# Hybrid layer: gated delta-rule scan, context attention and a gated feed-forward

A Trainium2 kernel in Tile, and a series of changes to it. Each change is traced through the code, then its result is given.

The kernel splits FP32 operands into F32R high and low parts and sums three TensorE matmuls for such a product, with ScalarE, VectorE and GpSimd doing the pointwise work. After the modulation and the attention keys, values and queries are built, the main loop solves and scans four pairs of heads. `weave` advances the generator `fill`, which supplies projections, between the steps of that loop. While `pinned[0]` is true, `Ordered` keeps TensorE instructions in program order; other ready work may be reordered, and each tag's `bufs` slots bound what is live. The output projection and the feed-forward follow, with the result stored by DMA.

## The kernel

This version passes the check below. Parts that the changes do not touch are left out, as marked.

~~~python
from contextlib import ExitStack
import concourse.bass as bass
import concourse.tile as tile
from concourse import mybir
F32 = mybir.dt.float32
F32R = mybir.dt.float32r
AF = mybir.ActivationFunctionType
ALU = mybir.AluOpType
AX = mybir.AxisListType
PSUM = bass.MemoryType.PSUM
DRAM = bass.MemoryType.DRAM
P = 128
D = 1024
KT = 8
NL = 512
NCX = 256
NA = NL + NCX
DFF = 2816
NFF = DFF // P
EPS = 1e-6
HD = 128
NH = 8
NP = 4
BIG = 1e30
NG, NX = 4, 1
NRM = "dve"
SOLVE = 2500000
POPS = (1, 3, 5, 7)
CHUNK, WK, W0, W1, RI, RS, RO = 1, 24, 66, 0, 3.0, 2.8, 2.0
RI0 = 2.4
NB = 6 - NX
POOLW = 0
KV = 10
GN = ''
FKS = '4466'
ORD = 'd4 g0 x0 x1 x2 x3 m0 x4 x5 x6 x7 x8 x9 x10 x11 y0 g1 p0 m1 y1 p1 g2 p2 m2 y2 p3 g3 p4 m3 y3 p5 p6 p7'
RK = 1.0
HB = 2
WS = [1.0, 1.0, 1.0]
WY = [2.0, 2.4, 0.8, 0.8, 1.0, 2.4]
TG = 1
WHB = 3
PMB = 1
XV, YV = 4, 0
NS = 2
MPA, MPD, MPO = .25, .14, .25
DA = '203242'
DAT = [(int(DA[i]), int(DA[i + 1])) for i in range(0, len(DA), 2)]
KPIN, LAG, FQ = 1, 3, 0
LPIN = 1
LORD = 'w0 w1 x0 x1 x2 w2 w3 h0 h1 w4 w5 w6 w7'
WB = 6
P0 = 1
GL = 4
UH = 3
OH = 3
D0, D1 = 4, 10
U0, U1 = 2, 5
RW = 10
AKP = 18
SPOOL = [int(c) for c in '123']
AP2 = 7
PIN = 1
RA = .6
F0, F1, F2, F3 = 3, 1, 1, 1
AQ, AK, AM, AR = 24, 10, 32, 10
C_ID, C_ONE, C_MS, C_MI, C_TRI = 0, 128, 256, 512, 768
C_COS, C_SIN, C_END = 1024, 1536, 2048
S_BMOD, S_CW, S_FW, S_FB, S_GNW, S_FNW, S_C, S_END = 0, 48, 120, 252, 296, 297, 305, 321
R_QW, R_QS, R_KW, R_KS, R_A, R_DT, R_C, R_END = 0, 128, 256, 384, 512, 528, 544, 1568
def hybrid_layer_body(tc, x, ctxt, xT, consts, cols, rows, w_mod1, w_mod2, w_av, w_aq, w_cm, w_pa, w_pd, w_out,
                      w_up, w_down, outT, dbg=None):
    nc = tc.nc
    V, A, G, SP = nc.vector, nc.scalar, nc.gpsimd, nc.sync
    pinned = [False]
    class Ordered:
        def matmul(self, *a, **k):
            i = nc.tensor.matmul(*a, **k)
            return tc.keep_in_program_order(i) if pinned[0] else i
        def transpose(self, *a, **k):
            i = nc.tensor.transpose(*a, **k)
            return tc.keep_in_program_order(i) if pinned[0] else i
    T = Ordered()
# ... lines 84 to 92 left out
    def tt(out, a, b, op, eng=None):
        (eng or V).tensor_tensor(out=out, in0=a, in1=b, op=op)
    def ts(out, a, s1, op0, s2=None, op1=None, eng=None):
        if op1 is None:
            (eng or V).tensor_scalar(out=out, in0=a, scalar1=s1, scalar2=None, op0=op0)
        else:
            (eng or V).tensor_scalar(out=out, in0=a, scalar1=s1, scalar2=s2, op0=op0, op1=op1)
    def stt(out, a, s, b, op0, op1):
        V.scalar_tensor_tensor(out=out, in0=a, scalar=s, in1=b, op0=op0, op1=op1)
    def act(out, a, f=AF.Copy, **kw):
        A.activation(out, a, f, **kw)
    def split(hi, lo, src):
        act(hi, src)
        tt(lo, src, hi, ALU.subtract)
    def mm3(ps, wh, wl, xh, xl, k, n):
        T.matmul(ps, wh, xh, start=(k == 0), stop=False)
        T.matmul(ps, wh, xl, start=False, stop=False)
        T.matmul(ps, wl, xh, start=False, stop=(k == n - 1))
    def mm(ps, a, b, start=True, stop=True):
        T.matmul(ps, a, b, start=start, stop=stop)
    with es:
        cp = es.enter_context(tc.tile_pool(name="cp", bufs=1))
        dp = es.enter_context(tc.tile_pool(name="dp", bufs=1, space=DRAM))
        ws = es.enter_context(tc.tile_pool(name="ws", bufs=2))
        ps_es = ExitStack()
        mmp = ps_es.enter_context(tc.tile_pool(name="mmp", bufs=2, space=PSUM, side="right", reuse_waits="tile"))
        xps = ps_es.enter_context(tc.tile_pool(name="xps", bufs=NX, space=PSUM, side="right", reuse_waits="tile"))
        def first():
            return tc.high_priority(offset=2000000)
        def sooner():
            return tc.high_priority(offset=3000000)
        def solver():
            return tc.high_priority(offset=SOLVE)
        def early():
            return tc.high_priority(offset=1000000)
        cr = es.enter_context(tc.tile_pool(name="cr", bufs=1, side="right"))
        cst = cr.tile([P, C_TRI], F32, name="cst")
# ... lines 130 to 135 left out
        cpad = cp.tile([P, S_END + 128], F32, name="col")
# ... lines 137 to 139 left out
        for o in (8, 32):
            ts(col[:, S_BMOD + o:S_BMOD + o + 8], col[:, S_BMOD + o:S_BMOD + o + 8], 1.0, ALU.add)
        mhalf = cp.tile([P, 32], F32, name="mhalf")
        V.memset(mhalf, -0.5)
        half6 = cpad[:, S_END:S_END + 6]
        G.memset(half6, 0.5)
        epss = {v: cpad[:, S_END + 6 + i:S_END + 7 + i] for i, v in enumerate((1.0, 4.0, 512.0))}
        for v, t in epss.items():
            G.memset(t, v * EPS)
        mod = cr.tile([P, 48], F32, name="mod")
        modc = cp.tile([P, 16], F32, name="modc")
# ... lines 151 to 154 left out
        def two(pool, k, by, name):
            t = pool.tile([P, 2 * k * NL + 64], F32R, align_bytes=512, name=name)
            return [t[:, by // 4 + i * k * NL:by // 4 + (i + 1) * k * NL].rearrange("p (k n) -> p k n", n=NL) for i in range(2)]
        def transpose(out, in_):
            T.transpose(out, in_, ident)
        def mbank():
            return mmp.tile([P, 512], F32, name="mb", tag="mm")
        def m2bank():
            return mmp2.tile([P, 512], F32, name="mc", tag="mc")
        def xbank():
            return xps.tile([P, 4, P], F32, name="xb", tag="x")
        flat = lambda t: t.rearrange("p a b -> p (a b)")
        def load_w(src, nk=KT, pool=None, bufs=OH, n=None):
            raw = ws.tile([P, 1024], F32, name="wraw", tag="wraw", bufs=2)
            hi = (pool or ws).tile([P, 1024], F32R, name="whi", tag="whi", bufs=bufs if pool else 3)
            lo = (pool or ws).tile([P, 1024], F32R, name="wlo", tag="wlo", bufs=bufs if pool else 3)
            n = n or nk * P
            with first() if pool is None else ExitStack():
                SP.dma_start(raw[:, 0:n], src)
                act(hi[:, 0:n], raw[:, 0:n])
                tt(lo[:, 0:n], raw[:, 0:n], hi[:, 0:n], ALU.subtract, G if pinned[0] and POOLW else V)
            return hi, lo
# ... lines 177 to 181 left out
        tdr = [dp.tile([P, NL], F32, name=f"tdr{i}") for i in range(2 * KT)]
        gdr = [dp.tile([P, NL], F32, name=f"gdr{i}") for i in range(NH)]
        gamdr = dp.tile([96, P], F32, name="gamdr")
        kTd = [dp.tile([P, NA], F32, name=f"kTd{i}") for i in range(NH)]
        qTd = [dp.tile([P, NL], F32, name=f"qTd{i}") for i in range(NH)]
        ktd = [dp.tile([P, NA], F32, name=f"ktd{i}") for i in range(NH)]
        vtd = [dp.tile([P, NA], F32, name=f"vtd{i}") for i in range(NH)]
        szd = [dp.tile([P, NL], F32, name=f"szd{i}") for i in range(NH)]
        atd = [dp.tile([P, NL], F32, name=f"atd{i}") for i in range(NH)]
        beta = cr.tile([P, 96], F32, name="beta")
        gam = cr.tile([P, 96], F32, name="gam")
        ngam = cp.tile([P, 96], F32, name="ngam")
        eg = cp.tile([P, 96], F32, name="eg")
        kdec = cp.tile([P, 96], F32, name="kdec")
        hks = [(cp if i else cr).tile([P, 6], F32, name=f"hk{i}") for i in range(NH)]
        glast = cp.tile([P, 96], F32, name="glast")
        qsc = [cp.tile([P, 8], F32, name=f"qsc{i}") for i in range(4)]
        rkk = [cp.tile([P, 6], F32, name=f"rkk{i}") for i in range(NH)]
        rkq = [cp.tile([P, 4], F32, name=f"rkq{i}") for i in range(NH)]
        hx_es = ExitStack()
        hxp = hx_es.enter_context(tc.tile_pool(name="hxp", bufs=1, side="right"))
        hxH = hxp.tile([P, KT, NL], F32R, name="hxH")
        hxL = Pairs()
        hx_pair = lambda dt: hxp.tile([P, 2, NL], dt, name="hxL", tag="hxL", bufs=KT // 2)
        st_es = ExitStack()
        stp = st_es.enter_context(tc.tile_pool(name="stp", bufs=1, side="right", reuse_waits="tile"))
        hc_es = ExitStack()
        hcp = hc_es.enter_context(tc.tile_pool(name="hcp", bufs=1, side="right"))
        hcH = hcp.tile([P, KT, NCX], F32R, name="hcH")
        hcL = Pairs()
        hc_pair = lambda dt: hcp.tile([P, 2, NCX], dt, name="hcL", tag="hcL", bufs=KT // 2)
        def cbuf():
            return stp.tile([P, NA], F32, name="co", tag="co", bufs=3)
# ... lines 215 to 235 left out
        def conv_proj(tile_idx, out, with_ctx):
# ... lines 237 to 239 left out
            t1 = stp.tile([P, NA], F32, name="t1", tag="t1", bufs=2)
# ... lines 241 to 245 left out
        def tokens(h, part, src):
            n = 4 if part == 0 else 6
            if part != 2:
                kss = stp.tile([P, 6], F32, name="gkss", tag="gkss", bufs=2)
            if part != 0:
                o = cbuf()
            def piece(c0, m):
                pb = xbank()
                for i in range(m):
                    transpose(pb[:, i, :], src[:, (c0 + i) * P:(c0 + i + 1) * P])
                with first():
                    if part == 1:
                        act(o[:, c0 * P:(c0 + m) * P], flat(pb)[:, 0:m * P])
                    if part != 2:
                        for i in range(m):
                            act(pb[:, i, :], pb[:, i, :], AF.Square, accum_out=kss[:, c0 + i:c0 + i + 1])
                    if part == 2:
                        for i in range(c0, c0 + m):
                            act(o[:, i * P:(i + 1) * P], pb[:, i - c0, :], AF.Copy, scale=hks[h][:, i:i + 1])
            def finish():
                with first():
                    if part != 0:
                        SP.dma_start((None, ktd, vtd)[part][h], o)
                    if part != 2:
                        rr, q = (rkq, rkk)[part][h], (128.0, 1.0)[part]
                        act(rr, kss[:, 0:n], AF.Identity, scale=q, bias=epss[4 * q])
                        tt(rr, rr, mhalf[:, 0:n], ALU.pow, G)
                    if part == 1:
                        act(hks[h], kss[:, 0:n], AF.Identity, scale=0.25, bias=epss[1.0])
                        tt(hks[h], hks[h], half6, ALU.pow, G)
            piece(0, 4)
            if part == 0:
                finish()
            else:
# ... lines 280 to 283 left out
        def flush(n=99):
            while late and n:
                late.pop(0)[1]()
                n -= 1
        def head_proj(h, part):
            o = cbuf()
            yield from conv_proj(8 * part + h, o, part != 0)
            head_out(h, part, o)
        def head_out(h, part, o):
            if part != 2:
                SP.dma_start((qTd, kTd)[part][h], o[:, 0:(NL if part == 0 else NA)])
            defer(lambda: tokens(h, part, o), (AQ, age[0], age[0])[part])
        def z_proj(h):
            ps = mbank()
            yield from gemm_steps(ps, load_w(w_cm[24 + h]), hxH, hxL)
            with first():
                tz = stp.tile([P, 512], F32, name="tz", tag="t1", bufs=2)
# ... lines 301 to 304 left out
        def gate_proj(c, pool=None):
            ps = mbank()
            yield from gemm_steps(ps, load_w(w_cm[32 + c]), hxH, hxL)
            with first():
                o = pool.tile([P, NL], F32, name="go", tag="gt", bufs=2) if pool else cbuf()
                act(o[:, 0:NL], ps, AF.Tanh, scale=0.5)
                SP.dma_start(tdr[c], o[:, 0:NL])
        def late_mods():
            cw = lmp[0].tile([P, D], F32, name="cw")
            ms = lmp[0].tile([P, 32], F32, name="ms")
            def row():
                return lmp[0].tile([P, D], F32, name="wl", tag="wl", bufs=2)
            SP.dma_start(cw, rows[R_C:R_END].partition_broadcast(P))
            th = row()
            act(th, cw, AF.Tanh, scale=0.5)
            stt(cw, th, 1.0, cw, ALU.add, ALU.mult)
            yield
            for j in range(32):
                wl = row()
                SP.dma_start(wl, w_mod2[j])
                tc.keep_in_program_order(V.scalar_tensor_tensor(out=wl, in0=wl, scalar=0.5, in1=cw, op0=ALU.mult, op1=ALU.mult,
                                                                accum_out=ms[:, j:j + 1]))
                if j % 8 == 7:
                    tt(mod[:, 9 + j:17 + j], ms[:, j - 7:j + 1], col[:, S_BMOD + 9 + j:S_BMOD + 17 + j], ALU.add)
                yield
        lm_es, lmp, mods, mcount = ExitStack(), [], late_mods(), [0.0]
        def more_mods(rate):
            mcount[0] += rate
            while mcount[0] >= 1:
                mcount[0] -= 1
                next(mods, None)
        order = [(h + i % 2, part) for h in range(0, NH, 2) for i, part in enumerate((1, 1, 2, 2))]
        def projections(i0, i1):
            for i in range(i0, i1):
                yield from head_proj(*order[i])
        tb_es = ExitStack()
        tbp = tb_es.enter_context(tc.tile_pool(name="tbp", bufs=1, side="right"))
        tabs = tbp.tile([P, 2, 512], F32, name="tabs")
        wrow = tbp.tile([P, 512], F32, name="wrow")
        m1_es = ExitStack()
        with m1_es:
            m1 = m1_es.enter_context(tc.tile_pool(name="m1", bufs=1))
            mps = m1_es.enter_context(tc.tile_pool(name="mps", bufs=NB, space=PSUM))
# ... lines 348 to 354 left out
            for op in LORD.split():
                i = int(op[1])
                with sooner():
                    if op[0] == "w":
                        wms.append(m1.tile([P, 4, 512], F32, name="wm", tag="in", bufs=WB))
                        ordered_load(wms[i], w_mod1[i // 2, i % 2])
                    elif op[0] == "h":
                        h, part = order[i]
                        raw = ws.tile([P, 1024], F32, name="wraw", tag="wraw", bufs=2)
                        ordered_load(raw, w_cm[8 * part + h])
                    else:
                        xs.append(m1.tile([P, 2, D], F32, name="xs", tag="in", bufs=WB))
                        ordered_load(xs[i], x[:, 2 * i - 2:2 * i, :] if i else ctxt)
                if op[0] == "h":
                    with first():
                        hi, lo = (m1.tile([P, 1024], F32R, name=n, tag=n, bufs=NS) for n in ("whi", "wlo"))
# ... lines 371 to 376 left out
            cs = m1.tile([P, 16], F32, name="cs")
# ... lines 378 to 380 left out
            cs4 = m1.tile([P, KT, 4], F32R, name="cs4")
            split(cs4[:, :, 0:2], cs4[:, :, 2:4], cs.rearrange("p (k two) -> p k two", two=2))
            ss = m1.tile([P, 6], F32, name="ss")
            rs = m1.tile([P, 6], F32, name="rs")
# ... lines 385 to 393 left out
            def gemv(nb, k0=0, k1=KT):
                if k0 == 0:
                    mpm[nb] = mps.tile([P, 512], F32, name="pm", tag="pm", bufs=PMB)[0:4]
                ps = mpm[nb]
                for k in range(k0, k1):
# ... lines 399 to 402 left out
                    if j == 0:
                        wmh = m1.tile([P, 2, 512], F32R, name="wmh", tag="wmh", bufs=WHB)
                        wml = m1.tile([P, 2, 512], F32R, name="wml", tag="wml", bufs=WHB)
# ... lines 406 to 409 left out
                if k1 == KT:
                    mrows[nb] = m1.tile([4, 512], F32, name="mrow", tag="mrow", bufs=2)
                    act(mrows[nb], ps)
            def mod_cols(nb, mrow):
# ... lines 414 to 418 left out
                for j, md in enumerate((mod, modc)):
                    tt(m2(md, 0)[:, :, ks], p4[:, :, :, j], m2(col, S_BMOD)[:, :, ks], ALU.add)
                    tt(m2(md, 0)[:, :, ks], p4[:, :, :, 2 + j], m2(md, 0)[:, :, ks], ALU.add)
            sides = ((hxH, hxL, mod, hx_pair), (hcH, hcL, modc, hc_pair))
            stash = [[pair(F32) for _ in range(KT // 2)] for pair in (hx_pair, hc_pair)]
            def x_cols(j):
                i, kp = j // 4, j % 4
                dst = stash[1][kp] if i == 0 else stash[0][kp][:, :, 256 * i - 256:256 * i]
                pt = mps.tile([P, 2, 256], F32, name="pt", tag="pt", bufs=NB - PMB - NS)
# ... lines 428 to 434 left out
            def modulate(kp):
                for (hh, hl, md, pair), st in zip(sides, stash):
                    n = hh.shape[2]
                    hfs = []
                    for a in range(2):
                        k = 2 * kp + a
                        hf = m1.tile([P, n], F32, name="hf", tag="hf%d" % n, bufs=HB)
# ... lines 442 to 451 left out
            def early_proj(k):
                if not hps:
                    for _ in range(NS):
                        hps.append((mbank(), mps.tile([P, NCX], F32, name="pc", tag="pc", bufs=NS)))
# ... lines 456 to 462 left out
            def warm(n):
                pz = mps.tile([P, 512], F32, name="pt", tag="pt", bufs=NB - PMB - NS)
# ... lines 465 to 490 left out
            for (h, part), (ps, pc) in zip(order[:NS], hps):
                o = cbuf()
                t1 = stp.tile([P, NA], F32, name="t1", tag="t1", bufs=2)
# ... lines 494 to 500 left out
        def decays(g1):
            rowt = g1.tile([P, 32], F32, name="rowt")
            SP.dma_start(rowt, rows[R_A:R_C].partition_broadcast(P))
            trt = g1.tile([P, 2, P], F32, name="trt")
            SP.dma_start(flat(trt), consts[:, C_TRI:C_COS])
            tri = (trt[:, 0, :], trt[:, 1, :])
            psc = g1.tile([P, 6, 32], F32, name="psc")
            yield psc
            da = g1.tile([P, 96], F32, name="da")
            e1 = g1.tile([P, 96], F32, name="e1")
            s1 = g1.tile([P, 96], F32, name="s1")
            s2 = g1.tile([P, 96], F32, name="s2")
            pl = g1.tile([P, 96], F32, name="pl")
# ... lines 514 to 551 left out
            gsb = g1.tile([96, P], F32, name="gsb")
# ... lines 553 to 555 left out
        ap_ = at_es.enter_context(tc.tile_pool(name="ap", bufs=1))
        KH = ap_.tile([P, 2, NA], F32R, name="KH")
        KL = ap_.tile([P, 2, NA], F32R, name="KL")
        VH = ap_.tile([P, 6, 256], F32R, name="VH")
        VL = ap_.tile([P, 6, 256], F32R, name="VL")
        QH = [ap_.tile([P, 2, NL], F32R, name=f"QH{i}") for i in range(4)]
        QL = [ap_.tile([P, 2, NL], F32R, name=f"QL{i}") for i in range(4)]
        kv_es = ExitStack()
        with kv_es:
            kvp = kv_es.enter_context(tc.tile_pool(name="kvp", bufs=1, reuse_waits="tile"))
            kps = kv_es.enter_context(tc.tile_pool(name="kps", bufs=1, space=PSUM, reuse_waits="tile"))
            qA = kvp.tile([P, 512], F32, name="qA")
            qB = kvp.tile([P, 512], F32, name="qB")
            kA = kvp.tile([P, 512], F32, name="kA")
            kB = kvp.tile([P, 512], F32, name="kB")
# ... lines 571 to 581 left out
            def columns(blk, t, qt):
                pt = kps.tile([P, 2, P], F32, name="pt", tag="pt", bufs=2)
                for j in range(2):
                    transpose(pt[:, j, :], qt[:, j * 128:j * 128 + 128])
                ts_ = slice(t * P, t * P + P)
                hi, lo = (KH, KL) if blk == 0 else (QH[blk - 2], QL[blk - 2])
                split(hi[:, :, ts_], lo[:, :, ts_], pt)
            pend, dec = [], decays(kvp)
            pinned[0] = KPIN
            psc = next(dec)
            for blk in range(6):
                if blk == 1:
# ... lines 594 to 597 left out
                for t in range(6 if blk < 2 else 4):
                    pq = kps.tile([P, 288], F32, name="pq", tag="pq", bufs=NB - 2)[:, 0:wn]
# ... lines 600 to 602 left out
                    for k in range(KT):
                        hi, lo = w2[k // wk]
                        wsl = slice((k % wk) * wn, (k % wk) * wn + wn)
                        T.matmul(pq, xh[:, k, sl], hi[:, wsl], start=(k == 0), stop=False)
                        T.matmul(pq, xl[:, k, sl], hi[:, wsl], start=False, stop=False)
                        T.matmul(pq, xh[:, k, sl], lo[:, wsl], start=False, stop=(k == KT - 1))
                    if len(pend) >= LAG:
                        columns(*pend.pop(0))
                    if (blk, t) in DAT:
                        next(dec, None)
                    if blk == 1:
                        split(VH[:, t, :], VL[:, t, :], pq[:, 0:256])
                        V.tensor_copy(psc[:, t, :], pq[:, 256:288])
                        continue
                    qt = kvp.tile([P, 256], F32, name="qt", tag="qt", bufs=LAG + 1)
                    tmp = kvp.tile([P, 256], F32, name="qtmp", tag="qtmp", bufs=2)
                    if blk == 0:
                        ss = kvp.tile([P, 2], F32, name="kss", tag="kss", bufs=2)
                        rk = kvp.tile([P, 2], F32, name="rk", tag="rk", bufs=2)
# ... lines 622 to 642 left out
            for i in range(FQ):
                next(fillA, None)
            while pend:
                columns(*pend.pop(0))
            pinned[0] = False
        tb_es.close()
        with at_es:
            at2 = at_es.enter_context(tc.tile_pool(name="at2", bufs=1, reuse_waits="tile"))
            aps = at_es.enter_context(tc.tile_pool(name="aps", bufs=1, space=PSUM, reuse_waits="tile"))
            def scores(h, t):
                sl = slice(t * P, t * P + P)
                pS = aps.tile([P, 1024], F32, name="pS", tag="pS")
                for (c0, n) in ((0, 512), (512, 256)):
                    o, kh, kl = pS[:, c0:c0 + n], KH[:, h // 4, c0:c0 + n], KL[:, h // 4, c0:c0 + n]
                    T.matmul(o, QH[h // 2][:, h % 2, sl], kh, start=True, stop=False)
                    T.matmul(o, QH[h // 2][:, h % 2, sl], kl, start=False, stop=False)
                    T.matmul(o, QL[h // 2][:, h % 2, sl], kh, start=False, stop=True)
                return pS
            def abank():
                return aps.tile([P, 512], F32, name="ab", tag="ab", bufs=NB - 2)
            hold = {}
            def norm(pm, r):
                if NRM == "act":
                    act(pm, pm, AF.Copy, scale=r)
                else:
                    ts(pm, pm, r, ALU.mult, eng=G if NRM == "pool" else V)
            def probs(h, t, pm):
                if t == 0:
                    hold["ao"] = at2.tile([P, NL], F32, name="ao", tag="ao", bufs=2)
                if t % 2 == 0:
                    hold["PH"] = at2.tile([P, 6, 256], F32R, name="PH", tag="PH", bufs=2)
                    hold["PL"] = at2.tile([P, 6, 256], F32R, name="PL", tag="PL", bufs=2)
# ... lines 675 to 692 left out
            def softmax(h, t, pS):
                mx = at2.tile([P, 4], F32, name="mx", tag="mx", bufs=4)
                pm = at2.tile([P, NA], F32, name="pm", tag="pm", bufs=3)
# ... lines 696 to 704 left out
            def attend():
                U = 4 * NH
# ... lines 707 to 709 left out
                for u in range(U + 2):
# ... lines 711 to 715 left out
                    nxt = None
                    if 0 < u <= U:
                        nxt = probs(*at(u - 1), pms.pop(u - 1))
                    yield F2
                    if pv is not None:
# ... lines 721 to 732 left out
        gq = ge.enter_context(tc.tile_pool(name="gq", bufs=1, reuse_waits="tile"))
        gps = ge.enter_context(tc.tile_pool(name="gps", bufs=NG, space=PSUM))
        gks = ge.enter_context(tc.tile_pool(name="gks", bufs=1, space=PSUM))
        with early():
            Y1 = gq.tile([P, 12, 32], F32, name="Y1")
            Y2 = [gq.tile([P, 6, 64], F32, name=f"Y2_{hh}") for hh in range(2)]
            TTm = gq.tile([P, 2, 12, P], F32, name="TTm")
            Tm = gq.tile([P, 12, 64], F32, name="Tm")
            for t in (TTm, Tm):
                G.memset(t, 0.0)
            gwh = gq.tile([P, 1], F32, name="gwh")
            ts(gwh, col[:, S_GNW:S_GNW + 1], 0.5, ALU.mult)
        def pbank():
            return gps.tile([P, 4, P], F32, name="pb", tag="pb")
        rqh = lambda p, hh: rkq[2 * p + hh]
        def gdn_prep(p, eng=G):
            kT = gq.tile([P, 2, NA], F32, name="kT", align_bytes=2048, tag="kT", bufs=2)
            for hh in range(2):
                SP.dma_start(kT[:, hh, :], kTd[2 * p + hh])
            g = gq.tile([P, 32], F32, name="g", tag="g", bufs=2)
            gT = gq.tile([P, 32], F32, name="gT", tag="gT", bufs=2)
# ... lines 754 to 761 left out
            NN = gq.tile([P, 12, P], F32, name="NN", align_bytes=2048, tag="NN", bufs=2)
            for hh in range(2):
                u = slice(6 * hh, 6 * hh + 6)
                Gb = gq.tile([P, 6, P], F32, name="Gb", tag="Gb", bufs=1)
                for d, D in ((0, NN[:, u, :]), (1, Gb)):
                    r0 = d * 48 + p * 12 + hh * 6
                    SP.dma_start(D.rearrange("p a b -> p (a b)"),
# ... lines 769 to 774 left out
        def gdn_solve(pre, eng):
            kT, gT, NN = pre
            for hh in range(2):
                for (c0, n) in ((0, 4), (4, 2)):
                    pb = gks.tile([P, 4, P], F32, name="pk", tag="pk")
                    for i in range(n):
                        sl = slice((c0 + i) * P, (c0 + i + 1) * P)
                        mm(pb[:, i, :], kT[:, hh, sl], kT[:, hh, sl])
                    u = slice(hh * 6 + c0, hh * 6 + c0 + n)
                    with sooner():
                        tt(NN[:, u, :], NN[:, u, :], pb[:, 0:n, :], ALU.mult)
                    yield
            with solver():
                q4 = lambda nm: gq.tile([P, 32, 32], F32, name=nm, align_bytes=2048, tag="q4", bufs=3)
                C = q4("C")
                for b in range(4):
                    sb = slice(32 * b, 32 * b + 32)
                    V.transpose(C[sb, :, 12:24].rearrange("p j u -> p u j"), NN[sb, :, sb])
                    act(C[sb, :, 0:12], NN[sb, :, sb].rearrange("p u j -> p j u"))
                G.memset(C[:, :, 24:32], 0.0)
                X = q4("X")
                V.transpose(flat(X), flat(C))
                tt(X, X, gT.unsqueeze(2).to_broadcast([P, 32, 32]), ALU.mult)
                R = q4("R")
                G.memset(R, 0.0)
                G.memset(flat(R)[:, 0:1024:33], 1.0)
                if True:
                    for j in range(31):
                        m, n = 31 - j, j + 1
                        prod = gq.tile([P, 272], F32, name="prod", tag="prod")
                        pv = prod[:, 0:m * n].rearrange("p (i k) -> p i k", k=n)
                        tt(pv, X[:, j, j + 1:32].unsqueeze(2).to_broadcast([P, m, n]),
                           R[:, j:j + 1, 0:n].to_broadcast([P, m, n]), ALU.mult, eng)
                        tt(R[:, j + 1:32, 0:n], R[:, j + 1:32, 0:n], pv, ALU.add, eng)
            pre.append(R)
        def gdn_solved(pre, keep, part=None):
            put = tc.keep_in_program_order if keep else lambda i: i
            with solver():
                if part != 1:
                    kT, gT, NN, R = pre
                    put(V.tensor_tensor(out=R, in0=R, in1=gT.unsqueeze(2).to_broadcast([P, 32, 32]), op=ALU.mult))
                if part != 0:
                    R = pre.pop()
                    pre += [gq.tile([P, 32, 32], F32, name=nm, align_bytes=2048, tag="q4", bufs=3) for nm in ("o_tr", "o_nt")]
                    for o, r in zip(pre[3:], (R, R.rearrange("p i k -> p k i"))):
                        put(V.transpose(o.rearrange("p u s -> p s u"), r))
        def gdn_inv(p, pre):
            kT, gT, NN, o_tr, o_nt = pre
            w3 = lambda t, c: flat(t)[:, 0:384].rearrange("p (u c) -> p u c", c=c)
            q = lambda a: slice(32 * a, 32 * a + 32)
            AB = ((0, 0, 1), (1, 1, 0), (0, 2, 3), (1, 3, 2))
            TOP = ((0, 1), (3, 2))
            HV = ((slice(0, 64), slice(64, 128)), (slice(64, 128), slice(0, 64)))
            us = (slice(0, 12), slice(12, 24))
            TT, TN = (o_tr, o_nt), (o_nt, o_tr)
            pys = [w3(pbank(), 32) for _ in AB]
            for u in range(12):
                for (d, a, b), py in zip(AB, pys):
                    mm(py[q(a), u, :], NN[q(b), u, q(a)], TT[d][q(b), 12 * d + u, :])
            with sooner():
                for i, ((d, a, b), py) in enumerate(zip(AB, pys)):
                    (V.tensor_copy if i % 2 else act)(Y1[q(a)], py[q(a)])
                for d, b in ((0, 2), (0, 3), (1, 0), (1, 1), (0, 0), (0, 1), (1, 2), (1, 3)):
                    G.tensor_copy(TTm[q(b), d, :, q(b)], TT[d][q(b), us[d], :])
                for d, b in ((0, 0), (0, 1), (1, 2), (1, 3)):
                    act(Tm[q(b), :, 32 * (b % 2):32 * (b % 2) + 32], TN[d][q(b), us[d], :])
            yield WY[0]
            pzs = [w3(pbank(), 32) for _ in AB]
            for u in range(12):
                for (d, e, f), pz in zip(AB, pzs):
                    mm(pz[q(e), u, :], TN[d][q(e), 12 * d + u, :], Y1[q(e), u, :])
            with sooner():
                for (d, e, f), pz in zip(AB, pzs):
                    (act if e % 2 else V.tensor_copy)(TTm[q(e), d, :, q(f)], pz[q(e)])
                for d in range(2):
                    a, b = TOP[d]
                    V.transpose(Tm[q(b), :, 32 * (a % 2):32 * (a % 2) + 32], TTm[q(a), d, :, q(b)])
            yield WY[1]
            for hh in range(2):
                pys = [w3(pbank(), 64) for _ in range(2)]
                for u in range(6):
                    for d in range(2):
                        sA, sB = HV[d]
                        mm(pys[d][sA, u, :], NN[sB, hh * 6 + u, sA], TTm[sB, d, hh * 6 + u, sB])
                with sooner():
                    for d in range(2):
                        sA, sB = HV[d]
                        (V.tensor_copy if d else act)(Y2[hh][sA], pys[d][sA])
                yield WY[2 + hh]
            for hh in range(2):
                pzs = [w3(pbank(), 64) for _ in range(2)]
                for u in range(6):
                    for d in range(2):
                        sA, sB = HV[d]
                        mm(pzs[d][sA, u, :], Tm[sA, hh * 6 + u, :], Y2[hh][sA, u, :])
                with sooner():
                    for d in range(2):
                        sA, sB = HV[d]
                        act(TTm[sA, d, hh * 6:hh * 6 + 6, sB], pzs[d][sA])
                yield WY[4 + hh]
        def gdn_load(p):
            qT = gpool[0].tile([P, 2, NL], F32, name="qT", tag="qT", bufs=1)
            ktok = gpool[0].tile([P, 12, P], F32, name="ktok", tag="ktok")
            vtok = gpool[0].tile([P, 12, P], F32, name="vtok", tag="vtok")
# ... lines 879 to 884 left out
        def gdn_scan(p, pre, seqs, nxt):
            kT = pre[0]
            qT, ktok, vtok = seqs
            S = [None, None]
# ... lines 889 to 891 left out
            def decay_mask(c):
                M2 = gpool[0].tile([P, 2, 2, P], F32, name="M2", tag="M2", bufs=4)
# ... lines 894 to 901 left out
            def intra(c):
                M2 = masks[c]
                pb = gks.tile([P, 4, P], F32, name="pqk", tag="pk")
# ... lines 905 to 911 left out
            for st in range(6):
                lat = st >= 2
                if st == 2:
                    oacc = gpool[0].tile([P, 2, 4, P], F32, name="oacc", tag="oacc")
# ... lines 916 to 924 left out
                for d in range(2):
                    c = seq[d][st]
                    if S[d] is not None:
                        r = gpool[0].tile([P, 2, P], F32, name="r", tag="r", bufs=2)
# ... lines 929 to 941 left out
                for d in range(2):
                    c = seq[d][st]
                    if st < 5:
                        dk = gpool[0].tile([P, 2, P], F32, name="dk", tag="dk", bufs=2)
# ... lines 946 to 949 left out
                    if lat:
                        dl = gpool[0].tile([P, 2, P], F32, name="dl", tag="dl", bufs=6)
# ... lines 952 to 955 left out
                    if st < 5:
# ... lines 957 to 959 left out
                        Sn = gpool[0].tile([P, 2, P], F32, name="S", tag="S", bufs=4)
# ... lines 961 to 982 left out
                if st >= 4:
                    for d in range(2):
                        c = seq[d][st]
                        PT = PTs[c]
# ... lines 987 to 992 left out
        def gdn_out(p):
            oacc = hold[p]
            oss = gpool[0].tile([P, 8], F32, name="oss", tag="oss", bufs=2)
            for i in range(8):
                junk = gpool[0].tile([P, 2, P], F32, name="gjunk", tag="dk", bufs=2)[:, 0, :]
                act(junk, oacc[:, i // 4, i % 4, :], AF.Square, accum_out=oss[:, i:i + 1])
            f = gpool[0].tile([P, 8], F32, name="f", tag="f", bufs=2)
# ... lines 1000 to 1008 left out
            for hh in range(2):
                sz = gpool[0].tile([P, NL], F32, name="sz", tag="sz", bufs=2)
# ... lines 1011 to 1021 left out
        def gsplit(h):
            if h % 2 == 0:
                if h < 4:
                    ts_ = [gq.tile([P, 32, 32], F32R, name="g_s", align_bytes=2048, tag="q4", bufs=3) for _ in range(2 if h == 0 else 1)]
                    if h == 2:
                        ts_.append(gq.tile([P, 12, P], F32R, name="g_n", align_bytes=2048, tag="NN", bufs=2))
                elif h == 4:
                    ts_ = [gq.tile([P, 12, P], F32R, name="g_n", align_bytes=2048, tag="NN", bufs=2),
                           gq.tile([P, 2, NA], F32R, name="g_k", align_bytes=2048, tag="kT", bufs=2)]
                else:
                    ts_ = [gq.tile([P, 2, NA], F32R, name="g_k", align_bytes=2048, tag="kT", bufs=2)]
                    ls = [gpool[0].tile([P, 2, 2, P], F32R, name="g_m", tag="M2", bufs=4) for _ in range(2)]
# ... lines 1034 to 1039 left out
        def gdn_reload():
            yield from gdn_out(2)
            for h in range(4):
                sz = gpool[0].tile([P, NL], F32, name="sz", tag="sz", bufs=2)
# ... lines 1044 to 1053 left out
        def filler():
            age[0] = AKP
            yield from projections(KV, 16)
            hc_es.close()
            gpool.append(ge.enter_context(tc.tile_pool(name="gp", bufs=1, reuse_waits="tile")))
            for h in range(NH):
                yield from head_proj(h, 0)
                ready.append(h)
# ... lines 1062 to 1068 left out
            atA = pas_es.enter_context(tc.tile_pool(name="atA", bufs=1, reuse_waits="tile"))
            atn = [None] * NH
            def load_at(pool, h0):
                if h0:
                    H, L = two(pool, 4, 192, "at4")
                else:
                    t = pool.tile([P, 8, NL], F32R, align_bytes=2048, name="at0")
                    H, L = t[:, 0:4], t[:, 4:8]
                for i in range(4):
                    gt = atA.tile([P, NL], F32, name="gt", tag="gt", bufs=2)
# ... lines 1079 to 1085 left out
            lmp.append(lm_es.enter_context(tc.tile_pool(name="lm", bufs=1, side="right", reuse_waits="tile")))
            next(mods)
            atB = pas_es.enter_context(tc.tile_pool(name="atB", bufs=1, side="right", reuse_waits="tile"))
            load_at(atB, 4)
            def finish_pa(c, pa):
                ga = atA.tile([P, 512], F32, name="ga", tag="gt", bufs=2)
# ... lines 1092 to 1100 left out
            yp = y_es.enter_context(tc.tile_pool(name="yp", bufs=1, side="right", reuse_waits="tile"))
            yt.extend(two(yp, KT, 192, "y2"))
            def finish_pd(c, pd):
                yH, yL = yt
                gd = yp.tile([P, 512], F32, name="gd", tag="gd", bufs=2)
                SP.dma_start(gd, tdr[KT + c])
                ga = yp.tile([P, 512], F32, name="ga", tag="ga", bufs=2)
# ... lines 1108 to 1139 left out
        count = [0.0]
        def weave(g, rate):
            for w in g:
                count[0] += rate * (w or 1)
                while count[0] >= 1.0:
                    count[0] -= 1.0
                    next(fill, None)
        def both(a, b):
# ... lines 1148 to 1150 left out
            yield from b
        def wait(n):
            for _ in range(n):
                yield
        hold = {}
        pinned[0] = True
        weave(wait(WK), 1.0)
        weave(gdn_solve(pre, G if 0 in SPOOL else V), RK)
        gdn_solved(pre, False)
        weave(wait(W0), 1.0)
        def stage(p, pre, nxt):
            inv = gdn_inv(p, pre)
            if nxt is not None:
                yield from both(inv, gdn_solve(nxt, G if p + 1 in SPOOL else V))
            else:
                yield from inv
        for p in range(NP):
# ... lines 1168 to 1175 left out
            weave(both(g, out) if p > 0 else g, RS)
            weave(wait(W1), 1.0)
        last = gdn_out(NP - 1)
        next(last)
        weave(wait(RW), 1.0)
        weave(last, RO)
        run(fill)
# ... lines 1183 to 1185 left out
        mmp2 = es.enter_context(tc.tile_pool(name="mmp2", bufs=8, space=PSUM, reuse_waits="tile"))
        x1p = es.enter_context(tc.tile_pool(name="x1p", bufs=1, reuse_waits="tile"))
        x1 = [x1p.tile([P, NL], F32, name=f"x1_{c}") for c in range(KT)]
        for c in range(KT):
            SP.dma_start(x1[c], xT[:, c, :])
        with ExitStack() as fe:
            fs = fe.enter_context(tc.tile_pool(name="fs", bufs=1, reuse_waits="tile"))
            HT = NL // 2
            half = lambda i: slice(i * HT, i * HT + HT)
            acc = [fs.tile([P, HT], F32, name=f"acc{i}") for i in range(2)]
            h2p = fe.enter_context(tc.tile_pool(name="h2p", bufs=1, reuse_waits="tile"))
            h2H, h2L = two(h2p, KT, 192, "h2")
            def add_sq(c, i):
                sq = fs.tile([P, HT], F32, name="sq", tag="sq", bufs=2)
                act(sq, x1[c][:, half(i)], AF.Square)
                if c == 0:
                    V.tensor_copy(acc[i], sq)
                elif c < KT - 1:
                    tt(acc[i], acc[i], sq, ALU.add)
                return sq
            def token_sums(i, last):
# ... lines 1207 to 1210 left out
                rc = fs.tile([P, 2], F32, name="rc", tag="rc", bufs=2)
                rsqrt(rc, pv[:, 0:2], 1.0 / D, EPS)
                return rc
            def token_rows(rc):
                pr = m2bank()[:, 0:HT]
                for t in range(2):
                    dg = fs.tile([P, P], F32, name="dg", tag="dg", bufs=2)
                    ts(dg, ident, rc[:, t:t + 1], ALU.mult)
                    mm(pr[:, t * P:(t + 1) * P], ones, dg)
                return pr
            def normed(i, pr):
                for c in range(KT):
                    t = fs.tile([P, HT], F32, name="t2", tag="t2", bufs=3)
                    stt(t, x1[c][:, half(i)], mod[:, 32 + c:33 + c], pr, ALU.mult, ALU.mult)
                    act(h2H[:, c, half(i)], t, AF.Identity, bias=mod[:, 24 + c:25 + c])
                    stt(h2L[:, c, half(i)], t, mod[:, 24 + c:25 + c], h2H[:, c, half(i)], ALU.add, ALU.subtract)
            def out_proj(c, w, cols):
                po = m2bank()[:, cols]
                for k in range(KT):
                    ks = slice(k * P, k * P + P)
                    mm3(po, w[0][:, ks], w[1][:, ks], yt[0][:, k, cols], yt[1][:, k, cols], k, KT)
                    more_mods(MPO)
                with first():
                    stt(x1[c][:, cols], po, mod[:, 16 + c:17 + c], x1[c][:, cols], ALU.mult, ALU.add)
            oe = ExitStack()
            wop = oe.enter_context(tc.tile_pool(name="wop", bufs=1, side="right", reuse_waits="tile"))
# ... lines 1237 to 1259 left out
            fp = fe.enter_context(tc.tile_pool(name="fp", bufs=1, side="right", reuse_waits="tile"))
            aH, aL = two(fp, NFF, 192, "a2")
            ups = [h * NFF + j for j in range(NFF) for h in range(2)]
            banks = {}
            def up(ci, w, cols, ks=range(KT)):
                if ci not in banks:
                    banks[ci] = m2bank()
                for k in ks:
                    sl = slice(k * P, k * P + P)
                    mm3(banks[ci][:, cols], w[0][:, sl], w[1][:, sl], h2H[:, k, cols], h2L[:, k, cols], k, KT)
            uu = []
            def up_finish(ci):
                ps = banks.pop(ci)
                u = fp.tile([P, NL], F32, name="u", tag="u", bufs=3)
                fw = col[:, S_FW + 3 * ci:S_FW + 3 * ci + 3]
                act(u, ps, AF.Identity, scale=fw[:, 1:2], bias=col[:, S_FB + ci:S_FB + ci + 1])
                stt(u[:, 1:NL], ps[:, 0:NL - 1], fw[:, 0:1], u[:, 1:NL], ALU.mult, ALU.add)
                stt(u[:, 0:NL - 1], ps[:, 1:NL], fw[:, 2:3], u[:, 0:NL - 1], ALU.mult, ALU.add)
                uu.append(u)
                if len(uu) == 2:
                    g_, v_ = uu
                    act(g_, g_, AF.Silu)
                    tt(g_, g_, v_, ALU.mult)
                    j = ci - NFF
                    split(aH[:, j, :], aL[:, j, :], g_)
                    uu.clear()
            ws_ = [load_w(w_up[ci]) for ci in ups[:UH]]
            for i in range(2):
                for k in range(KT):
# ... lines 1289 to 1293 left out
                    if i == 0 and k == U1:
                        with first():
                            normed(1, token_rows(rc))
            for ci in ups[:UH]:
                up_finish(ci)
            for ci in ups[UH:]:
                up(ci, load_w(w_up[ci]), slice(0, NL))
                up_finish(ci)
            pinned[0] = False
            fnw = lambda c: col[:, S_FNW + c:S_FNW + c + 1]
            DK = ((0, 8), (8, 8), (16, 6))
            def down(po, cols, ws_, at=lambda k: None):
                for (k0, n), w in zip(DK, ws_):
                    for k in range(n):
# ... lines 1308 to 1315 left out
            def emit(i, pr):
                h = half(i)
                ot = fs.tile([P, KT, HT], F32, name="ot", tag="ot")
                for j in (KT - 1, *range(KT - 1)):
                    if j == KT - 1:
                        stt(ot[:, j, :], x1[j][:, h], fnw(j), pr, ALU.mult, ALU.mult)
                    else:
                        tt(ot[:, j, :], x1[j][:, h], pr, ALU.mult)
                for (c0, n) in ((KT - 1, 1), (0, 3), (3, 2), (5, 2)):
                    SP.dma_start(outT[c0:c0 + n, :, h].rearrange("c p n -> p c n"), ot[:, c0:c0 + n, :])
# ... lines 1326 to 1347 left out
_OUT = (KT, P, NL)
# ... lines 1349 to 1397 left out
_ORDER = ["x", "ctxt", "xT", "consts", "cols", "rows", "w_mod1", "w_mod2", "w_av", "w_aq", "w_cm", "w_pa", "w_pd",
          "w_out", "w_up", "w_down"]
def kernel(**inputs):
# ... lines 1401 to 1406 left out
    for name in _ORDER:
        arr = arrays[name]
        feed[f"in_{name}_dram"] = arr
        args.append(nc.dram_tensor(f"in_{name}_dram", arr.shape, mybir.dt.from_np(arr.dtype), kind="ExternalInput").ap())
    out = nc.dram_tensor("out_0_dram", _OUT, F32, kind="ExternalOutput").ap()
# ... lines 1412 to 1417 left out
~~~

## The check

Each version is built for the chip and then run in the instruction-level simulator with its race detector on. The run must end, and the outputs must be finite and agree with the reference within bounds. A version can fail by a data race (a PSUM bank conflict among them), a semaphore race, a deadlock, NaN or inf, wrong values, a read of memory that it has not written, or a refusal by the build. The simulator fills memory that was never written with NaN and refuses most reads of bytes that still belong to an earlier tile. Tile gives a tile its slot at its first write; tiles of one tag take their slots in the order in which the code first writes them, while other ready work may be reordered; a deadlock over slots is found when the kernel is built.

## Change 1, to the kernel above

This one passes the check and is taken as given; a later change starts from it.

~~~diff
--- before.py
+++ after.py
@@ -26,7 +26,8 @@
 NRM = "dve"
 SOLVE = 2500000
 POPS = (1, 3, 5, 7)
-CHUNK, WK, W0, W1, RI, RS, RO = 1, 24, 66, 0, 3.0, 2.8, 2.0
+CHUNK, WK, W0, W1, RI, RS, RO = 1, 24, 74, 0, 3.0, 2.8, 2.0
+WC = 8
 RI0 = 2.4
 NB = 6 - NX
 POOLW = 0
@@ -58,7 +59,7 @@
 U0, U1 = 2, 5
 RW = 10
 AKP = 18
-SPOOL = [int(c) for c in '123']
+SPOOL = [int(c) for c in '0123']
 AP2 = 7
 PIN = 1
 RA = .6
@@ -141,9 +142,10 @@
             ts(col[:, S_BMOD + o:S_BMOD + o + 8], col[:, S_BMOD + o:S_BMOD + o + 8], 1.0, ALU.add)
         mhalf = cp.tile([P, 32], F32, name="mhalf")
         V.memset(mhalf, -0.5)
-        half6 = cpad[:, S_END:S_END + 6]
-        G.memset(half6, 0.5)
-        epss = {v: cpad[:, S_END + 6 + i:S_END + 7 + i] for i, v in enumerate((1.0, 4.0, 512.0))}
+        half12 = cpad[:, S_END:S_END + 12]
+        G.memset(half12[:, 0:6], -0.5)
+        G.memset(half12[:, 6:12], 0.5)
+        epss = {v: cpad[:, S_END + 12 + i:S_END + 13 + i] for i, v in enumerate((1.0, 4.0, 512.0))}
         for v, t in epss.items():
             G.memset(t, v * EPS)
         mod = cr.tile([P, 48], F32, name="mod")
@@ -157,7 +159,10 @@
             return [t[:, by // 4 + i * k * NL:by // 4 + (i + 1) * k * NL].rearrange("p (k n) -> p k n", n=NL) for i in range(2)]
         def transpose(out, in_):
             T.transpose(out, in_, ident)
+        spare = []
         def mbank():
+            if spare:
+                return flat(spare[0].tile([P, 4, P], F32, name="pb", tag="pb"))
             return mmp.tile([P, 512], F32, name="mb", tag="mm")
         def m2bank():
             return mmp2.tile([P, 512], F32, name="mc", tag="mc")
@@ -193,10 +198,10 @@
         ngam = cp.tile([P, 96], F32, name="ngam")
         eg = cp.tile([P, 96], F32, name="eg")
         kdec = cp.tile([P, 96], F32, name="kdec")
-        hks = [(cp if i else cr).tile([P, 6], F32, name=f"hk{i}") for i in range(NH)]
+        rks = [cp.tile([P, 12], F32, name=f"rk{i}") for i in range(NH)]
+        rkk, hks = [r[:, 0:6] for r in rks], [r[:, 6:12] for r in rks]
         glast = cp.tile([P, 96], F32, name="glast")
         qsc = [cp.tile([P, 8], F32, name=f"qsc{i}") for i in range(4)]
-        rkk = [cp.tile([P, 6], F32, name=f"rkk{i}") for i in range(NH)]
         rkq = [cp.tile([P, 4], F32, name=f"rkq{i}") for i in range(NH)]
         hx_es = ExitStack()
         hxp = hx_es.enter_context(tc.tile_pool(name="hxp", bufs=1, side="right"))
@@ -269,10 +274,13 @@
                     if part != 2:
                         rr, q = (rkq, rkk)[part][h], (128.0, 1.0)[part]
                         act(rr, kss[:, 0:n], AF.Identity, scale=q, bias=epss[4 * q])
-                        tt(rr, rr, mhalf[:, 0:n], ALU.pow, G)
-                    if part == 1:
-                        act(hks[h], kss[:, 0:n], AF.Identity, scale=0.25, bias=epss[1.0])
-                        tt(hks[h], hks[h], half6, ALU.pow, G)
+                        if part == 1:
+                            act(hks[h], kss[:, 0:n], AF.Identity, scale=0.25, bias=epss[1.0])
+                        with sooner():
+                            if part == 1:
+                                tt(rks[h], rks[h], half12, ALU.pow, G)
+                            else:
+                                tt(rr, rr, mhalf[:, 0:n], ALU.pow, G)
             piece(0, 4)
             if part == 0:
                 finish()
@@ -762,7 +770,8 @@
             NN = gq.tile([P, 12, P], F32, name="NN", align_bytes=2048, tag="NN", bufs=2)
             for hh in range(2):
                 u = slice(6 * hh, 6 * hh + 6)
-                Gb = gq.tile([P, 6, P], F32, name="Gb", tag="Gb", bufs=1)
+                Gb = (gq.tile([P, 6, P], F32, name="Gb", tag="Gb", bufs=1) if p else
+                      flat(gq.tile([P, 32, 32], F32, name="Gq", align_bytes=2048, tag="q4", bufs=3))[:, 0:768].rearrange("p (a b) -> p a b", b=P))
                 for d, D in ((0, NN[:, u, :]), (1, Gb)):
                     r0 = d * 48 + p * 12 + hh * 6
                     SP.dma_start(D.rearrange("p a b -> p (a b)"),
@@ -1053,6 +1062,7 @@
         gpool, ready = [], []
         def filler():
             age[0] = AKP
+            spare.append(gps)
             yield from projections(KV, 16)
             hc_es.close()
             gpool.append(ge.enter_context(tc.tile_pool(name="gp", bufs=1, reuse_waits="tile")))
@@ -1156,8 +1166,14 @@
         pinned[0] = True
         weave(wait(WK), 1.0)
         weave(gdn_solve(pre, G if 0 in SPOOL else V), RK)
-        gdn_solved(pre, False)
-        weave(wait(W0), 1.0)
+        msk = gq.tile([P, 2, P], F32, name="msk")
+        tc.keep_in_program_order(G.tensor_copy(out=msk, in_=cst[:, C_MI:C_MI + 256].rearrange("p (a b) -> p a b", b=P)))
+        msk_i = (msk[:, 0, :], msk[:, 1, :])
+        weave(wait(W0 - WC), 1.0)
+        spare.clear()
+        weave(wait(WC), 1.0)
+        gdn_solved(pre, True)
+        weave(wait(WC), 1.0)
         def stage(p, pre, nxt):
             inv = gdn_inv(p, pre)
             if nxt is not None:
~~~

## Change 2, to the kernel above

~~~diff
--- before.py
+++ after.py
@@ -26,7 +26,8 @@
 NRM = "dve"
 SOLVE = 2500000
 POPS = (1, 3, 5, 7)
-CHUNK, WK, W0, W1, RI, RS, RO = 1, 24, 66, 0, 3.0, 2.8, 2.0
+CHUNK, WK, W0, W1, RI, RS, RO = 1, 24, 74, 0, 3.0, 2.8, 2.0
+WC = 8
 RI0 = 2.4
 NB = 6 - NX
 POOLW = 0
@@ -58,7 +59,7 @@
 U0, U1 = 2, 5
 RW = 10
 AKP = 18
-SPOOL = [int(c) for c in '123']
+SPOOL = [int(c) for c in '0123']
 AP2 = 7
 PIN = 1
 RA = .6
@@ -157,7 +158,10 @@
             return [t[:, by // 4 + i * k * NL:by // 4 + (i + 1) * k * NL].rearrange("p (k n) -> p k n", n=NL) for i in range(2)]
         def transpose(out, in_):
             T.transpose(out, in_, ident)
+        spare = []
         def mbank():
+            if spare:
+                return flat(spare[0].tile([P, 4, P], F32, name="pb", tag="pb"))
             return mmp.tile([P, 512], F32, name="mb", tag="mm")
         def m2bank():
             return mmp2.tile([P, 512], F32, name="mc", tag="mc")
@@ -272,7 +276,8 @@
                         tt(rr, rr, mhalf[:, 0:n], ALU.pow, G)
                     if part == 1:
                         act(hks[h], kss[:, 0:n], AF.Identity, scale=0.25, bias=epss[1.0])
-                        tt(hks[h], hks[h], half6, ALU.pow, G)
+                        with sooner():
+                            tt(hks[h], hks[h], half6, ALU.pow, G)
             piece(0, 4)
             if part == 0:
                 finish()
@@ -1053,6 +1058,7 @@
         gpool, ready = [], []
         def filler():
             age[0] = AKP
+            spare.append(gps)
             yield from projections(KV, 16)
             hc_es.close()
             gpool.append(ge.enter_context(tc.tile_pool(name="gp", bufs=1, reuse_waits="tile")))
@@ -1156,8 +1162,10 @@
         pinned[0] = True
         weave(wait(WK), 1.0)
         weave(gdn_solve(pre, G if 0 in SPOOL else V), RK)
+        weave(wait(W0), 1.0)
         gdn_solved(pre, False)
-        weave(wait(W0), 1.0)
+        weave(wait(WC), 1.0)
+        spare.clear()
         def stage(p, pre, nxt):
             inv = gdn_inv(p, pre)
             if nxt is not None:
~~~

The change moves the first `gdn_solve` to GpSimd, issues `gdn_solved` unpinned after a longer wait, and lets `mbank` take banks from `gps` until `spare.clear()` just before the stages. Two things are to be checked: whether the unpinned VectorE work of `gdn_solved` holds back nothing that `R` depends on, and whether every `pb` slot lent to `mbank` is released before `gdn_inv` needs it.

`gdn_solve` issues the whole chain of `R` before `gdn_solved` is called: `C` and `X` from `NN`, then 31 trips of a product and an add on GpSimd. Each read in the chain is issued before anything that `gdn_solved` writes, and the unpinned VectorE work waits only on earlier instructions. It holds back nothing that `R` needs.

Tag `pb` has `NG` = 4 slots, and `mbank` draws on them while `spare` holds `gps`. `head_proj` yields only inside `conv_proj`, so after the last step of `weave(wait(WC), 1.0)` a projection stands open with its sum in a `pb` bank. `spare.clear()` changes later calls only.

`gdn_inv` opens four more banks in `pys`. At `u = 0` three matmuls take the three free slots; the fourth needs the projection's. That slot is freed after the projection's remaining matmuls, which later fill steps issue, and `pinned[0]` keeps them behind the fourth matmul. Five banks over four slots close the circle: deadlock.

Verdict: it deadlocks.

Result: the version deadlocked.

~~~text
DeadlockException: Deadlock detected!
Tile kT_5910 (needed by I-5911, InstDMACopy from kernel.py::756) is waiting for a slot of tag 'kT' (without tag= or offset=, a tile's tag is its name) of pool 'gq' (bufs=2); all of that tag's slots are held by kT_3895, kT_4817.
Tile NN_5925 (needed by I-5927, InstDMACopy from kernel.py::773) is waiting for a slot of tag 'NN' (without tag= or offset=, a tile's tag is its name) of pool 'gq' (bufs=2); all of that tag's slots are held by NN_3910, NN_4832.
Tile Gb_5944 (needed by I-5953, InstDMACopy from kernel.py::773) is waiting for a slot of tag 'Gb' (without tag= or offset=, a tile's tag is its name) of pool 'gq' (bufs=1); all of that tag's slots are held by Gb_5926.
[cut]
~~~

## Change 3, on top of change 1

~~~diff
--- before.py
+++ after.py
@@ -1166,14 +1166,8 @@
         pinned[0] = True
         weave(wait(WK), 1.0)
         weave(gdn_solve(pre, G if 0 in SPOOL else V), RK)
-        msk = gq.tile([P, 2, P], F32, name="msk")
-        tc.keep_in_program_order(G.tensor_copy(out=msk, in_=cst[:, C_MI:C_MI + 256].rearrange("p (a b) -> p a b", b=P)))
-        msk_i = (msk[:, 0, :], msk[:, 1, :])
-        weave(wait(W0 - WC), 1.0)
-        spare.clear()
-        weave(wait(WC), 1.0)
-        gdn_solved(pre, True)
-        weave(wait(WC), 1.0)
+        gdn_solved(pre, False)
+        weave(wait(W0), 1.0)
         def stage(p, pre, nxt):
             inv = gdn_inv(p, pre)
             if nxt is not None:
~~~

The change removes `msk`, calls `gdn_solved` unpinned directly after the first `gdn_solve`, and drops `spare.clear()`, so `mbank` keeps drawing from `gps`. Two things are to be checked: whether `mbank` and `pbank` can share the `pb` slots through all the stages without a circular wait, and whether the VectorE instructions of `gdn_solved` can wait for `R` without blocking work that `R` needs.

`pb` has `NG` = 4 slots. `spare` still holds `gps` after the diff, so `mbank` and `pbank` share them in the stages. `filler` stops only at a `yield`, and `z_proj`, where it stands at the first `gdn_inv`, yields only inside `gemm_steps`, so a projection is open there with its partial sum in one `pb` bank.

The first `gdn_inv` opens four banks in `pys` and issues 48 matmuls before its first `yield`. At `u = 0` the first three take the three free slots, and the fourth waits for the projection's. That slot is released once the projection's sum is finished and read. Its remaining matmuls come from later fill steps, and with `pinned[0]` true TensorE keeps them behind the waiting fourth matmul. Neither can go first, so the build deadlocks there.

`gdn_solved` is no part of this circle. `R` comes from `X` and 31 GpSimd trips, all issued earlier in `gdn_solve`, and its VectorE readers are unpinned, so waiting for `R` blocks none of its producers.

Verdict: it deadlocks.

Result: the version deadlocked.

~~~text
DeadlockException: Deadlock detected!
Tile kT_5858 (needed by I-5859, InstDMACopy from kernel.py::759) is waiting for a slot of tag 'kT' (without tag= or offset=, a tile's tag is its name) of pool 'gq' (bufs=2); all of that tag's slots are held by kT_3883, kT_4752.
Tile NN_5873 (needed by I-5875, InstDMACopy from kernel.py::777) is waiting for a slot of tag 'NN' (without tag= or offset=, a tile's tag is its name) of pool 'gq' (bufs=2); all of that tag's slots are held by NN_3898, NN_4767.
Tile Gb_5892 (needed by I-5901, InstDMACopy from kernel.py::777) is waiting for a slot of tag 'Gb' (without tag= or offset=, a tile's tag is its name) of pool 'gq' (bufs=1); all of that tag's slots are held by Gb_5874.
[cut]
~~~

## Change 4, to the kernel above

This one passes the check and is taken as given; a later change starts from it.

~~~diff
--- before.py
+++ after.py
@@ -26,7 +26,8 @@
 NRM = "dve"
 SOLVE = 2500000
 POPS = (1, 3, 5, 7)
-CHUNK, WK, W0, W1, RI, RS, RO = 1, 24, 66, 0, 3.0, 2.8, 2.0
+CHUNK, WK, W0, W1, RI, RS, RO = 1, 24, 74, 0, 3.0, 2.8, 2.0
+WC = 8
 RI0 = 2.4
 NB = 6 - NX
 POOLW = 0
@@ -58,7 +59,7 @@
 U0, U1 = 2, 5
 RW = 10
 AKP = 18
-SPOOL = [int(c) for c in '123']
+SPOOL = [int(c) for c in '0123']
 AP2 = 7
 PIN = 1
 RA = .6
@@ -157,7 +158,10 @@
             return [t[:, by // 4 + i * k * NL:by // 4 + (i + 1) * k * NL].rearrange("p (k n) -> p k n", n=NL) for i in range(2)]
         def transpose(out, in_):
             T.transpose(out, in_, ident)
+        spare = []
         def mbank():
+            if spare:
+                return flat(spare[0].tile([P, 4, P], F32, name="pb", tag="pb"))
             return mmp.tile([P, 512], F32, name="mb", tag="mm")
         def m2bank():
             return mmp2.tile([P, 512], F32, name="mc", tag="mc")
@@ -272,7 +276,8 @@
                         tt(rr, rr, mhalf[:, 0:n], ALU.pow, G)
                     if part == 1:
                         act(hks[h], kss[:, 0:n], AF.Identity, scale=0.25, bias=epss[1.0])
-                        tt(hks[h], hks[h], half6, ALU.pow, G)
+                        with sooner():
+                            tt(hks[h], hks[h], half6, ALU.pow, G)
             piece(0, 4)
             if part == 0:
                 finish()
@@ -1053,6 +1058,7 @@
         gpool, ready = [], []
         def filler():
             age[0] = AKP
+            spare.append(gps)
             yield from projections(KV, 16)
             hc_es.close()
             gpool.append(ge.enter_context(tc.tile_pool(name="gp", bufs=1, reuse_waits="tile")))
@@ -1156,8 +1162,11 @@
         pinned[0] = True
         weave(wait(WK), 1.0)
         weave(gdn_solve(pre, G if 0 in SPOOL else V), RK)
-        gdn_solved(pre, False)
-        weave(wait(W0), 1.0)
+        weave(wait(W0 - WC), 1.0)
+        spare.clear()
+        weave(wait(WC), 1.0)
+        gdn_solved(pre, True)
+        weave(wait(WC), 1.0)
         def stage(p, pre, nxt):
             inv = gdn_inv(p, pre)
             if nxt is not None:
~~~

## Change 5, on top of change 4

~~~diff
--- before.py
+++ after.py
@@ -1058,7 +1058,7 @@
         gpool, ready = [], []
         def filler():
             age[0] = AKP
-            spare.append(gps)
+            pass
             yield from projections(KV, 16)
             hc_es.close()
             gpool.append(ge.enter_context(tc.tile_pool(name="gp", bufs=1, reuse_waits="tile")))
@@ -1162,11 +1162,10 @@
         pinned[0] = True
         weave(wait(WK), 1.0)
         weave(gdn_solve(pre, G if 0 in SPOOL else V), RK)
-        weave(wait(W0 - WC), 1.0)
-        spare.clear()
-        weave(wait(WC), 1.0)
+        weave(wait(W0), 1.0)
         gdn_solved(pre, True)
         weave(wait(WC), 1.0)
+        spare.clear()
         def stage(p, pre, nxt):
             inv = gdn_inv(p, pre)
             if nxt is not None:
~~~

The change stops adding `gps` to `spare`, so `mbank` always draws from `mmp`, and joins the two waits before the pinned `gdn_solved` into one. Two things are to be checked: whether the two `mm` slots of `mmp` can serve the projections woven into that wait without a circular wait, and whether the pinned VectorE instructions of `gdn_solved` precede nothing that `R` depends on.

`spare` starts as `[]` and `filler` now runs `pass`, so the test in `mbank` is false on each call and `spare.clear()` empties an empty list. The four `pb` slots serve `pbank` alone, and `gdn_inv` opens at most four at a time. `filler` runs its projections one after another, and `head_out` uses `o` once `conv_proj` returns. The readers of a projection's `mm` banks are therefore issued before the next projection's matmuls, so a wait for an `mm` slot points back in program order and closes no circle.

`R` is written by `G.memset` and by 31 trips of a product and an add on GpSimd. Those read `X`, built from `NN` through `C`, and all of it is issued inside the first `gdn_solve`. The three kept VectorE instructions of `gdn_solved` are issued 74 steps later, after every producer of `R`, so keeping their program order holds back none of those producers. `o_tr` and `o_nt` take the `q4` slots of `C` and `X`, whose last readers also lie in `gdn_solve`.

Verdict: it passes the check.

Result: the version passed the check.

## Change 6, on top of change 5

~~~diff
--- before.py
+++ after.py
@@ -1162,10 +1162,8 @@
         pinned[0] = True
         weave(wait(WK), 1.0)
         weave(gdn_solve(pre, G if 0 in SPOOL else V), RK)
+        gdn_solved(pre, False)
         weave(wait(W0), 1.0)
-        gdn_solved(pre, True)
-        weave(wait(WC), 1.0)
-        spare.clear()
         def stage(p, pre, nxt):
             inv = gdn_inv(p, pre)
             if nxt is not None:
~~~

The change calls `gdn_solved` unpinned directly after the first `gdn_solve`, ahead of the wait of `W0` steps, and removes the trailing wait and `spare.clear()`. Two things are to be checked: whether VectorE work of `gdn_solved` at solver priority can wait for the GpSimd-built `R` without blocking work that `R` needs, and whether `o_tr` and `o_nt` get `q4` slots whose earlier readers can finish.

The first `gdn_solve` still gets `G` as `eng`, so `R` is finished by the add of trip `j = 30` on GpSimd. Its 31 trips read `X` and `R` and reuse the single `prod` slot, which each trip's add frees before the next product. `X` comes from `C` and `gT`, and `C` from `NN`, all issued before `gdn_solved`. The multiply and two transposes of `gdn_solved` are plain VectorE instructions, since `keep` is `False`; they wait for `R`, and every instruction of its chain is issued before them. Solver priority cannot reverse those data dependencies, so `R` completes.

`q4` has three slots, filled in order by `C`, `X` and `R`. `o_tr` needs the slot of `C`, whose last reader is `V.transpose(flat(X), flat(C))`. `o_nt` needs the slot of `X`, whose last reader is the product of trip 30. Both precede `gdn_solved`, and `R` keeps the third slot for the transposes. `spare` stays empty, so `gdn_inv` has the four `pb` slots for its four `pys`.

Verdict: it passes the check.

Result: the version passed the check.

## Change 7, to the kernel above

~~~diff
--- before.py
+++ after.py
@@ -43,7 +43,7 @@
 PMB = 1
 XV, YV = 4, 0
 NS = 2
-MPA, MPD, MPO = .25, .14, .25
+MPA, MPD = .25, .14
 DA = '203242'
 DAT = [(int(DA[i]), int(DA[i + 1])) for i in range(0, len(DA), 2)]
 KPIN, LAG, FQ = 1, 3, 0
@@ -63,6 +63,7 @@
 PIN = 1
 RA = .6
 F0, F1, F2, F3 = 3, 1, 1, 1
+HCO, QO = 16, 16
 AQ, AK, AM, AR = 24, 10, 32, 10
 C_ID, C_ONE, C_MS, C_MI, C_TRI = 0, 128, 256, 512, 768
 C_COS, C_SIN, C_END = 1024, 1536, 2048
@@ -319,7 +320,7 @@
             act(th, cw, AF.Tanh, scale=0.5)
             stt(cw, th, 1.0, cw, ALU.add, ALU.mult)
             yield
-            for j in range(32):
+            for j in range(24):
                 wl = row()
                 SP.dma_start(wl, w_mod2[j])
                 tc.keep_in_program_order(V.scalar_tensor_tensor(out=wl, in0=wl, scalar=0.5, in1=cw, op0=ALU.mult, op1=ALU.mult,
@@ -327,6 +328,24 @@
                 if j % 8 == 7:
                     tt(mod[:, 9 + j:17 + j], ms[:, j - 7:j + 1], col[:, S_BMOD + 9 + j:S_BMOD + 17 + j], ALU.add)
                 yield
+        def gate_mods(pool, fs):
+            two_rows = lambda: fs.tile([P, 2, D], F32, name="wl2", tag="ot")
+            cw = pool.tile([P, D], F32, name="cw2")
+            ms = pool.tile([P, 8], F32, name="ms2")
+            SP.dma_start(cw, rows[R_C:R_END].partition_broadcast(P))
+            th = two_rows()
+            act(th[:, 0], cw, AF.Tanh, scale=0.5)
+            stt(cw, th[:, 0], 1.0, cw, ALU.add, ALU.mult)
+            yield
+            for j in range(0, 8, 2):
+                wl = two_rows()
+                SP.dma_start(wl, w_mod2[24 + j:26 + j].rearrange("j p d -> p j d"))
+                yield
+                for i in range(2):
+                    tc.keep_in_program_order(V.scalar_tensor_tensor(out=wl[:, i], in0=wl[:, i], scalar=0.5, in1=cw, op0=ALU.mult,
+                                                                    op1=ALU.mult, accum_out=ms[:, j + i:j + i + 1]))
+                yield
+            tt(mod[:, 40:48], ms, col[:, S_BMOD + 40:S_BMOD + 48], ALU.add)
         lm_es, lmp, mods, mcount = ExitStack(), [], late_mods(), [0.0]
         def more_mods(rate):
             mcount[0] += rate
@@ -421,6 +440,7 @@
                     tt(m2(md, 0)[:, :, ks], p4[:, :, :, 2 + j], m2(md, 0)[:, :, ks], ALU.add)
             sides = ((hxH, hxL, mod, hx_pair), (hcH, hcL, modc, hc_pair))
             stash = [[pair(F32) for _ in range(KT // 2)] for pair in (hx_pair, hc_pair)]
+            hcp.tile([P, HCO], F32, name="hco")
             def x_cols(j):
                 i, kp = j // 4, j % 4
                 dst = stash[1][kp] if i == 0 else stash[0][kp][:, :, 256 * i - 256:256 * i]
@@ -558,6 +578,7 @@
         KL = ap_.tile([P, 2, NA], F32R, name="KL")
         VH = ap_.tile([P, 6, 256], F32R, name="VH")
         VL = ap_.tile([P, 6, 256], F32R, name="VL")
+        ap_.tile([P, QO], F32, name="qo")
         QH = [ap_.tile([P, 2, NL], F32R, name=f"QH{i}") for i in range(4)]
         QL = [ap_.tile([P, 2, NL], F32R, name=f"QL{i}") for i in range(4)]
         kv_es = ExitStack()
@@ -579,8 +600,9 @@
                         o5 = tmp[:, h * 128:h * 128 + 128].rearrange("p (a two f) -> p a two f", two=2, f=32)
                         tt(o5[:, :, hf, :], s5[:, :, 1 - hf, :], b4[:, :, hf, :], ALU.mult)
                 tt(out, out, tmp, ALU.add)
-            def columns(blk, t, qt):
-                pt = kps.tile([P, 2, P], F32, name="pt", tag="pt", bufs=2)
+            def columns(blk, t, qt, pt=None):
+                if pt is None:
+                    pt = kps.tile([P, 2, P], F32, name="pt", tag="pt", bufs=2)
                 for j in range(2):
                     transpose(pt[:, j, :], qt[:, j * 128:j * 128 + 128])
                 ts_ = slice(t * P, t * P + P)
@@ -614,7 +636,7 @@
                         split(VH[:, t, :], VL[:, t, :], pq[:, 0:256])
                         V.tensor_copy(psc[:, t, :], pq[:, 256:288])
                         continue
-                    qt = kvp.tile([P, 256], F32, name="qt", tag="qt", bufs=LAG + 1)
+                    qt = ap_.tile([P, 256], F32, name="qt", tag="qt", bufs=LAG + 1)
                     tmp = kvp.tile([P, 256], F32, name="qtmp", tag="qtmp", bufs=2)
                     if blk == 0:
                         ss = kvp.tile([P, 2], F32, name="kss", tag="kss", bufs=2)
@@ -642,8 +664,6 @@
             chunk[0] = 1
             for i in range(FQ):
                 next(fillA, None)
-            while pend:
-                columns(*pend.pop(0))
             pinned[0] = False
         tb_es.close()
         with at_es:
@@ -1229,7 +1249,6 @@
                 for k in range(KT):
                     ks = slice(k * P, k * P + P)
                     mm3(po, w[0][:, ks], w[1][:, ks], yt[0][:, k, cols], yt[1][:, k, cols], k, KT)
-                    more_mods(MPO)
                 with first():
                     stt(x1[c][:, cols], po, mod[:, 16 + c:17 + c], x1[c][:, cols], ALU.mult, ALU.add)
             oe = ExitStack()
@@ -1296,9 +1315,14 @@
                             normed(1, token_rows(rc))
             for ci in ups[:UH]:
                 up_finish(ci)
+            gates = gate_mods(fp, fs)
             for ci in ups[UH:]:
                 up(ci, load_w(w_up[ci]), slice(0, NL))
                 up_finish(ci)
+                if ci % 2:
+                    next(gates, None)
+            for _ in gates:
+                pass
             pinned[0] = False
             fnw = lambda c: col[:, S_FNW + c:S_FNW + c + 1]
             DK = ((0, 8), (8, 8), (16, 6))
@@ -1315,7 +1339,7 @@
                     return add_sq(c, i)
             def emit(i, pr):
                 h = half(i)
-                ot = fs.tile([P, KT, HT], F32, name="ot", tag="ot")
+                ot = fs.tile([P, 2, D], F32, name="ot", tag="ot").rearrange("p a (b n) -> p (a b) n", n=HT)
                 for j in (KT - 1, *range(KT - 1)):
                     if j == KT - 1:
                         stt(ot[:, j, :], x1[j][:, h], fnw(j), pr, ALU.mult, ALU.mult)
~~~

The change computes the last eight `mod` columns in a new `gate_mods` during the up-projection, drops `more_mods` from `out_proj`, moves `qt` to `ap_`, adds padding tiles and removes the closing drain of `pend`. Two things are to be checked: whether every `mod` column is written before its first reader, and whether `columns` writes every slice of `QH` and `QL` that `scores` reads.

`late_mods` now runs 24 rows and stores at `j` = 7, 15 and 23, which covers `mod[:, 16:40]`. `gate_mods` covers the other eight rows in four pairs and ends with the write of `mod[:, 40:48]`. `for _ in gates:` exhausts it before `down` is defined, so the moved columns are written ahead of the down-projection.

`columns` is the writer of `QH` and `QL`, one 128-column slice `ts_` per call. The printed block loop calls it `if len(pend) >= LAG`, with `LAG` = 3, and at most one entry is popped per trip before that trip's `qt` exists. After `blk` 5, `t` 3, three entries are left: `t` = 1, 2 and 3 of `blk` 5. The diff deletes the `while pend:` drain that wrote them and adds no other call.

Those entries belong to `QH[blk - 2]`, which is `QH[3]`, columns 128 to 511. `scores` reads `QH[h // 2][:, h % 2, sl]`, so heads 6 and 7 at `t` = 1 read bytes never written as `QH3`, which can still belong to a tile of a pool closed earlier, such as `m1`. The simulator refuses that read.

Verdict: it reads memory that it has not written, or goes out of bounds.

Result: the version read memory that it had not written, or went out of bounds.

~~~text
RuntimeError: Attempt to read data for sbuf tensor QH3_725 (id: 137) accessed memory that's potentially conflicting with
  - wm_243 (line 378, 
~~~
